# A change to a kernel

A Trainium2 kernel in raw Bass. Each change is traced through the code before it is run; then its result is given, and at the end why.

## The inputs

From the reference program:

~~~python
D_MODEL = 1024
BATCH = 1
SEQ = 512
DEPTH = 2
N_MIXERS = 2
N_CONV_LAYERS = (DEPTH + 1) // 2
N_ATTN_LAYERS = DEPTH // 2
CONV_WIDTH = 3
N_HEADS = 16
HEAD_DIM = D_MODEL // N_HEADS
GRID_W = 64
WIN_H_MAX = 8
WIN_W = 16
D_FF = 4 * D_MODEL
NORM_EPS = 1e-6
kernel_name = "hybrid_shortconv_natten2d_encoder"
_drawn_inputs = setup_inputs
def setup_inputs(seed: int = 0) -> dict:
    key = jax.random.key(seed)
    ks = jax.random.split(key, 16)
    d = D_MODEL
    f32 = jnp.float32
    nrm = lambda k, shp, s: jax.random.normal(k, shp, f32) * s
    return {
        "x": nrm(ks[0], (BATCH, SEQ, d), 1.0),
        "norm_mix": 1.0 + nrm(ks[1], (DEPTH, d), 0.05),
        "conv_w_in": nrm(ks[2], (N_CONV_LAYERS, d, 3 * d), d ** -0.5),
        "conv_w": nrm(ks[3], (N_CONV_LAYERS, CONV_WIDTH, d), CONV_WIDTH ** -0.5),
        "conv_w_out": nrm(ks[4], (N_CONV_LAYERS, d, d), d ** -0.5),
        "attn_w_qkv": nrm(ks[5], (N_ATTN_LAYERS, d, 3 * d), d ** -0.5),
        "attn_rpb": nrm(ks[6], (N_ATTN_LAYERS, N_HEADS, 2 * WIN_H_MAX - 1, 2 * WIN_W - 1), 0.5),
        "attn_w_o": nrm(ks[7], (N_ATTN_LAYERS, d, d), d ** -0.5),
        "norm_mlp": 1.0 + nrm(ks[8], (DEPTH, d), 0.05),
        "mlp_w_up": nrm(ks[9], (DEPTH, d, D_FF), d ** -0.5),
        "mlp_w_down": nrm(ks[10], (DEPTH, D_FF, d), D_FF ** -0.5),
        "norm_final": 1.0 + nrm(ks[11], (d,), 0.05),
    }
def setup_inputs(seed=0):
    import zlib
    import numpy as np
    out = dict(_drawn_inputs(seed))
    spreads = {}
    factors = {}
    for name, (base, spread) in spreads.items():
        noise = np.random.default_rng([zlib.crc32(name.encode()), seed]).standard_normal(out[name].shape)
        drawn = base * np.exp(spread * noise) if base else spread * noise
        out[name] = __import__('jax').numpy.asarray(drawn.astype(out[name].dtype))
    for name, factor in factors.items():
        out[name] = (out[name] * factor).astype(out[name].dtype)
    return out
~~~

## The kernel

This version passes the check below. Parts that the changes do not touch are left out, as marked.

~~~python
import concourse.bass as bass
from concourse import mybir
from contextlib import ExitStack
P = 128
D = 1024
SEQ = 512
KT = D // P
HEADS = 16
HD = D // HEADS
ROWS, GW, WIN = 8, 64, 16
CHUNKS = 4
EPS = 1e-6
# ... lines 13 to 19 left out
W_WO = W_QK + 16
W_MLP1 = W_WO + 14
W_END = W_MLP1 + MLP_UNITS
# ... lines 23 to 45 left out
def mlp_first(n, c):
    return (W_MLP1 if n else W_MLP0) + (22 + 28 * (c - 1) if c else 0)
# ... lines 48 to 93 left out
def ring_of(w):
    if w < W_OUT:
        return w
    for first, at in ((W_MLP0, W_OUT), (W_MLP1, W_OUT + 52)):
        if first <= w < first + 8:
            return at + w - first
    if W_V <= w < W_MLP1:
        return W_OUT + 8 + w - W_V
    return None
# ... lines 103 to 106 left out
def part_of(w):
    if W_V <= w < W_V + 16 and w - W_V not in (4, 5):
        at = w - W_V
        name = [p for p, first in V_UNIT.items() if first == at - at % 2][0]
        return 0, PART[name], at % 2
    if W_WO <= w < W_MLP1:
        return 1, PART[WO_ORDER[(w - W_WO) // 2]], (w - W_WO) % 2
    return None
UNIT_OF_RING = [w for w in range(W_END) if ring_of(w) is not None]
# ... lines 116 to 136 left out
def encoder(nc, x, x_tok, wave, weights, blocks, sevens, small, gains, rpb, out):
# ... lines 138 to 140 left out
    with ctx:
# ... lines 142 to 157 left out
        ones = sb("ones", [P, P])
        ident = sb("ident", [P, P])
        tok = sb("tok", [P, 5, 4])
        sqa = sb("sqa", [P, 4, 2, 4])
        nrm = sb("nrm", [P, 6, 4])
# ... lines 163 to 305 left out
        chain = sem("chain")
# ... lines 307 to 310 left out
        std_ready = sem("std_ready")
# ... lines 312 to 333 left out
        sq_acc = sem("sq_acc")
        rms_ready = sem("rms_ready")
# ... lines 336 to 380 left out
            return (y_in[role], 16 * q) if q else (y_first[role], 16)
        def source(w):
            r = ring_of(w)
            if r is not None:
                return raw_all[:, D * (r % 4):D * (r % 4 + 1)], raw_in[r % 4], 16 * (r // 4)
            q = [t for t in range(N_MATRIX) if MATRIX[t][0] <= w < MATRIX[t][0] + 14][0]
            pos, u = divmod(w - MATRIX[q][0], 2)
            name = MATRIX[q][1][pos]
            role, there, count = {"P1": ("Y11", *loaded(q, "Y11")), "P2": ("Y21", *loaded(q, "Y21")),
                                  "P3": ("Y22", *loaded(q, "Y22")), "P5": ("Y12", t_sum, 2 * q + 1),
                                  "P6": ("T2", t_sum, 2 * q + 2), "P7": ("Y11", t3_in, 16 * (q + 1)),
                                  "P4": ("Y21", t4_in, 16 * (q + 1))}[name]
            return room[ROOMS[q][role]][:, D * u:D * (u + 1)], there, count
        def a_place(n, half):
            return KT + 2 * KT * (n - 1) + KT * half
        def x_count(tc, pos):
            return {"P1": 4, "P2": 12, "P6": 15, "P5": 16}.get(order_of(tc)[pos], 13 + pos)
        def pos_of(tc, name):
            return order_of(tc).index(name)
        def block_count(tc, name):
            order = order_of(tc)
            return {"P4": 1, "P1": 2, "P5": 3, "P6": 4, "P2": 5, order[4]: 6}.get(name, 7)
        def block_source(tc, pos):
            return X_BLOCK[{"P1": "X11", "P2": "X12", "P4": "X22", "P5": "X22", "P7": "X21", "P6": "X11",
                            "P3": "X12"}[order_of(tc)[pos]]]
        block = ctx.enter_context(nc.Block())
        @block.sync
        def _(sp):
            sp.dma_start(par[:], small).then_inc(par_in, 16)
            for k in range(KT):
                sp.dma_start(xT[:, k, :], x[k]).then_inc(x_in[k], 16)
                if k:
                    sp.dma_start(raw_all[:, 4 * P * k:4 * P * (k + 1)], wave[k]).then_inc(first_in[k], 16)
            plain = [w for w in UNIT_OF_RING if part_of(w) is None]
            def ring_source(r):
                w = UNIT_OF_RING[r]
                if part_of(w) is None:
                    return weights[plain.index(w)]
                i, part, u = part_of(w)
                at = slice(D * u, D * u + D)
                return sevens[i, Y_ROLES.index(part)][:, at] if part in Y_ROLES else t_dram[i][int(part[1]) - 1][:, at]
            def load_ring(first, last):
                for r in range(first, last):
                    sp.wait_ge(w_split, UNIT_OF_RING[r - 4] + 1)
                    if UNIT_OF_RING[r] in (W_V, W_WO):
                        sp.wait_ge(t_made[0 if UNIT_OF_RING[r] == W_V else 1], 16 * 4)
                    sp.dma_start(raw_all[:, D * (r % 4):D * (r % 4 + 1)], ring_source(r)).then_inc(raw_in[r % 4], 16)
                    if r == 16:
                        sp.wait_ge(ssq_added, KT - 1)
                        for t in range(4):
                            sp.dma_start(xs[:, t, :], x_tok[t]).then_inc(xs_in, 16)
            def load_matrix(q, roles=LOAD_ORDER):
                before = {at: role for role, at in ROOMS[q - 1].items()}
                for role in roles:
                    was = before[ROOMS[q][role]]
                    if q == SEQ_ATTN:
                        sp.wait_ge(pv_done, 2 * KT)
                        sp.wait_ge(s_lo["S4"], 2)
                    elif was != "free":
                        sp.wait_ge(w_split, part_end(q - 1, LAST_USE[was]))
                    elif q in (2, SEQ_ATTN + 1):
                        sp.wait_ge(x_lo, 19 * by_unit(1 if q == 2 else CHUNKS + 1) + 16)
                    else:
                        sp.wait_ge(w_split, part_end(q - 2, "P4"))
                    if was == "T2" and q != SEQ_ATTN:
                        sp.wait_ge(t3_in, 16 * q)
                        sp.wait_ge(t4_in, 16 * q)
                    sp.dma_start(room[ROOMS[q][role]], blocks[q, Y_ROLES.index(role)]).then_inc(y_in[role], 16)
            load_ring(4, W_OUT + 4)
            load_matrix(1)
            load_ring(W_OUT + 4, W_OUT + 8)
# ... lines 452 to 458 stand in the diff
                load_ring(ends[i], ends[i + 1])
            for q in range(SEQ_ATTN + 1, N_MATRIX):
                load_matrix(q)
            sp.wait_ge(out_act, 1)
            sp.dma_start(out[1], xn[1]).then_inc(stored, 16)
            sp.wait_ge(out_act, 2)
            sp.dma_start(out[0], xn[0]).then_inc(stored, 16)
            sp.wait_ge(out_act, 3)
            sp.dma_start(out[2][:, 512:D], xn[2][:, 512:D]).then_inc(stored, 16)
            for t in (2, 3):
                sp.wait_ge(out_ready, t - 1)
                sp.dma_start(out[t][:, 0:512], xn[t][:, 0:512]).then_inc(stored, 16)
            sp.wait_ge(stored, 16 * 5)
        @block.gpsimd
        def _(pool):
            def add_sums(q):
                at = ROOMS[q]
                pool.wait_ge(t_sum, 2 * q + 2)
                pool.wait_ge(w_split, part_end(q, "P1"))
                pool.dma_start(room[at["Y11"]], room[at["T2"]], accum_op=ALU.add).then_inc(t3_in, 16)
                pool.wait_ge(w_split, part_end(q, "P2"))
                pool.dma_start(room[at["Y21"]], room[at["T2"]], accum_op=ALU.add).then_inc(t4_in, 16)
            def load_bias(j):
                if j > 1:
                    pool.wait_ge(s_free, 2 * (j - 1))
                pool.dma_start(head_bias[j % 2], bias_dram[:, 2 * j:2 * j + 2, :]).then_inc(bias_in[j % 2], 16)
            pool.memset(ones[:], 1.0).then_inc(const_ready, 1)
            pool.memset(ident[:], 0.0).then_inc(const_ready, 1)
            pool.wait_ge(const_ready, 2)
            pool.affine_select(out=ident[:], in_=ident[:], compare_op=ALU.not_equal, fill=1.0, base=0,
                               pattern=[[-1, P]], channel_multiplier=1).then_inc(const_ready, 1)
            pool.memset(zp, 0.0).then_inc(pad_zero, 1)
            pool.memset(sqa[:], 0.0).then_inc(sqa_zero, 1)
            pool.memset(masked, MASKED).then_inc(masks, 1)
            pool.wait_ge(ssq_added, KT - 1)
            for r in range(ROWS):
                pool.dma_start(rows_dram[:, r, :, :], rpb[:, :, 7 - r:15 - r]).then_inc(rows_in, 16)
            pool.wait_ge(masks, 1)
            for j in range(KT):
                pool.dma_start(bias_dram[:, 2 * j:2 * j + 2, :], masked.rearrange("p (h k) -> p h k", h=2)
                               ).then_inc(masked_out, 16)
            for role in LOAD_ORDER:
                pool.dma_start(room[ROOMS[0][role]], blocks[0, Y_ROLES.index(role)]).then_inc(y_first[role], 16)
            pool.dma_start(gb[:], gains).then_inc(gb_in, 16)
            pool.wait_ge(rows_in, 16 * ROWS)
            pool.wait_ge(masked_out, 16 * KT)
            for c in range(WIN):
                for blk in (0, 1, 3):
                    col = WIN * blk + c
                    start = min(max(col - WIN // 2, 0), GW - WIN)
                    at, first = start - KEYS[blk][0], start - col + WIN - 1
                    dst = bias_dram[8 * c:8 * c + 8, :, BIAS_AT[blk] + 8 * at:BIAS_AT[blk] + 8 * at + 128]
                    src = rows_dram[:, :, first:first + WIN, :].rearrange("h r c k -> r h (c k)")
                    pool.dma_start(dst, src).then_inc(tiles_in, 16)
            def negative_in(i, u):
                pool.dma_start(negated[2 * i + u], sevens[i, 3 * u]).then_inc(seven_in[2 * i + u], 16)
            def t_copies(i):
                for t, role in ((0, "Y12"), (2, "Y11"), (3, "Y21")):
                    pool.dma_start(t_dram[i][t], sevens[i, Y_ROLES.index(role)]).then_inc(t_copied, 16)
            def t1_made(i):
                pool.wait_ge(t_copied, 16 * 3 * (i + 1))
                pool.wait_ge(negatives, 2 * i + 1)
                pool.dma_start(t_dram[i][0], negated[2 * i], accum_op=ALU.add).then_inc(t_made[i], 16)
            def t2_stored(i):
                pool.wait_ge(negatives, 2 * i + 2)
                pool.dma_start(t_dram[i][1], negated[2 * i + 1]).then_inc(t_stored, 16)
            def t2_made(i):
                pool.wait_ge(t_stored, 16 * (i + 1))
                pool.wait_ge(t_made[i], 16)
                pool.dma_start(t_dram[i][1], t_dram[i][0], accum_op=ALU.add).then_inc(t_made[i], 16)
            def t34_made(i):
                pool.wait_ge(t_made[i], 16 * 2)
                for t in (2, 3):
                    pool.dma_start(t_dram[i][t], t_dram[i][1], accum_op=ALU.add).then_inc(t_made[i], 16)
            negative_in(0, 0)
            t_copies(0)
            t1_made(0)
            pool.wait_ge(t_made[0], 16)
            negative_in(0, 1)
            add_sums(0)
            t2_stored(0)
            t2_made(0)
# ... lines 541 to 550 stand in the diff
            load_bias(1)
            t1_made(1)
            t2_stored(1)
            t2_made(1)
            pool.memset(v_shift[3][HD:P, :], 0.0).then_inc(shift_zero, 1)
            pool.wait_ge(v_add, 4)
            for half in range(2):
                f = slice(512 * half, 512 * half + 512)
                for s in range(4):
                    if s:
                        pool.dma_start(v_shift[s - 1][HD:P, f], v_tile[s][0:HD, f]).then_inc(v_in[half], 16)
                    pool.dma_start(v_shift[s][0:HD, f], v_tile[s][HD:P, f]).then_inc(v_in[half], 16)
            t34_made(1)
            for j in range(2, KT):
                load_bias(j)
            for q in range(SEQ_ATTN, N_MATRIX):
                add_sums(q)
            last = N_SECOND - 1
            pool.wait_ge(gb_in, 16)
            pool.wait_ge(xb_lo, 7 * by_block(last) + 7)
            for t in range(2):
                pool.wait_ge(adds, adds_after(last, "P2") - 1 + t)
                pool.tensor_tensor(xg[t][:, 0:512], xs[:, t, 0:512], gb[:, 0:512], ALU.mult).then_inc(xg_ready, 1)
            pool.wait_ge(adds, adds_after(last, "P3"))
            pool.wait_ge(rms_ready, 7)
            for t in (1, 0):
                pool.tensor_tensor(xg[t][:, 512:D], xs[:, t, 512:D], gb[:, 512:D], ALU.mult).then_inc(xg_ready, 1)
            for t in range(2):
                pool.wait_ge(adds, adds_after(last, "P7") - 3 + t)
                pool.tensor_tensor(xw[t], xs[:, 2 + t, 512:D], gb[:, 512:D], ALU.mult).then_inc(xw_ready, 1)
        @block.tensor
        def _(pe):
            def three(dst, sh, sl, mh, ml, start, stop, again=False):
                nc.tensor.matmul(dst, sh, mh, start=start, stop=False, skip_group_check=again)
                nc.tensor.matmul(dst, sh, ml, start=False, stop=False, skip_group_check=again)
                return nc.tensor.matmul(dst, sl, mh, start=False, stop=stop, skip_group_check=again)
            def unit(w, b, half=None, ready=None, ks=range(KT)):
                wh, wl = first_form(wh_all, w), first_form(wl_all, w)
                cols = slice(0, SEQ) if half is None else slice(256 * half, 256 * half + 256)
                pe.wait_ge(w_split, w + 1)
                for k in ks:
                    if ready is not None:
                        pe.wait_ge(a_ready, ready + max(k + 1, 2))
                    last = three(bank[b][:, cols], wh[:, k, :], wl[:, k, :], a_h[:, k, cols], a_l[:, k, cols],
                                 k == 0, k == KT - 1, half is not None)
                if half != 0 and KT - 1 in ks:
                    last.then_inc(unit_done, 1)
            def transposes(n, half):
                for t in range(2):
                    pe.wait_ge(xn_odd if t else xn_even, 2 * (n - 1) + half + 1)
                    for k in range(KT):
                        b = norm_banks(n, half)[k // 2]
                        at = 256 * (k % 2) + P * t
                        last = nc.tensor.transpose(bank[b][:, at:at + P], xn[2 * half + t][:, P * k:P * k + P], ident[:])
                        if t and k % 2:
                            last.then_inc(tr_done, 1)
            def second(tc):
                order = order_of(tc)
                for pos, name in enumerate(order):
                    w = second_first(tc) + 2 * pos
                    b = first_bank(tc, name)
                    if name == "P1":
                        pe.wait_ge(adds, adds_before(tc))
                        if tc == 0:
                            pe.wait_ge(h_ready, 6)
                        elif tc in BY_UNIT:
                            pe.wait_ge(relu_done, 8 * (by_unit(tc) - 1) + 6)
                        else:
                            pe.wait_ge(c_sum, 3 * by_block(tc) + 1)
                    if name == "P5" and tc == 0:
                        pe.wait_ge(h_ready, 8)
                    if name == "P5" and tc not in BY_UNIT:
# ... lines 623 to 789 left out
            for _ in range(11):
                nc.tensor.matmul(bank[5][:, 0:P], ones[:], ident[:], start=True, stop=True)
# ... lines 792 to 801 left out
            for k in range(1, KT):
# ... lines 803 to 814 left out
                if k == KT - 2:
                    pe.wait_ge(ssq_added, KT - 1)
                    for t in range(4):
                        last = nc.tensor.matmul(sums[:, t:t + 1], ssq[:, P * t:P * t + P], ones[:, 0:1],
# ... lines 819 to 821 left out
            nc.tensor.matmul(spread[:], ones[:], diag, start=True, stop=True).then_inc(spread_done, 1)
# ... lines 823 to 899 left out
            pe.wait_ge(w_split, W_MLP1)
# ... lines 901 to 909 left out
        def _(act):
# ... lines 911 to 938 left out
            def root(n, half):
                act.wait_ge(var_ready, 1 + 2 * (n - 1) + half + 1)
                at = slice(2 * half, 2 * half + 2)
                nc.scalar.activation(nrm[:, 2, at], nrm[:, 1, at], ACT.Sqrt).then_inc(std_ready, 1)
            def normalised(n, t):
                act.wait_ge(rms_ready, 2 * (n - 1) + t // 2 + 1)
                nc.scalar.activation(xn[t], xs[:, t, :], ACT.Copy, scale=nrm[:, 5, t:t + 1]).then_inc(xn_even, 1)
            def last_root(t):
                act.wait_ge(var_ready, 9)
                act.wait_ge(sq_acc, sum(SQ_PER) - 1 + t)
                nc.scalar.activation(nrm[:, 2, 2 + t:3 + t], sqa[:, 3, 0, 2 + t:3 + t], ACT.Sqrt, scale=1.0 / D,
                                     bias=nrm[:, 0, 2 + t:3 + t]).then_inc(std_ready, 1)
            def last_result(t):
                act.wait_ge(xw_ready, t + 1)
                act.wait_ge(rms_ready, 8 + t)
                nc.scalar.activation(xn[2 + t][:, 512:D], xw[t], ACT.Copy, scale=nrm[:, 5, 2 + t:3 + t]).then_inc(out_act, 1)
# ... lines 955 to 1013 left out
            def second(tc):
# ... lines 1015 to 1042 left out
                else:
                    act.wait_ge(xg_ready, 3)
                    act.wait_ge(rms_ready, 7)
                    nc.scalar.activation(xn[1], xg[1], ACT.Copy, scale=nrm[:, 5, 1:2]).then_inc(out_act, 1)
# ... lines 1047 to 1053 left out
                for t in range(2):
                    act.wait_ge(adds, adds_after(tc, "P7") + t + 1)
                    squares(n, 2 + t, 0)
                    if n == 4:
                        last_root(t)
                        if t == 0:
                            act.wait_ge(xg_ready, 4)
                            nc.scalar.activation(xn[0], xg[0], ACT.Copy, scale=nrm[:, 5, 0:1]).then_inc(out_act, 1)
# ... lines 1062 to 1093 left out
            nc.scalar.activation(tok[:, 4, :], ones[:, 0:4], ACT.Copy)
# ... lines 1095 to 1106 left out
            nc.scalar.activation(wh_all[:, 0, 0:512], raw_all[:, 0:512], ACT.Copy).then_inc(half_hi, 1)
            act.wait_ge(var_ready, 1)
            nc.scalar.activation(tok[:, 1, :], tok[:, 0, :], ACT.Sqrt).then_inc(std_ready, 1)
            act.wait_ge(unit_done, 1)
            nc.scalar.activation(wh_all[:, 0, 512:1024], raw_all[:, 512:1024], ACT.Copy).then_inc(w_hi, 1)
            for w in range(5, W_B + 4):
                hi(w)
            for m in range(KT):
                hi(W_B + m + 4)
                x_first(0, m)
                if m > 4:
                    x_sums(0, m - 5)
                if m == 3:
                    negate(0)
            second(0)
            mlp(0)
            def round_q(j):
                act.wait_ge(unit_done, qk_unit(j, 0) + 1)
                nc.scalar.activation(q_h, bank[q_bank(j)][:], ACT.Copy, scale=HD ** -0.5).then_inc(qk_hi, 1)
            def round_k(j):
                act.wait_ge(unit_done, qk_unit(j, 1) + 1)
                nc.scalar.activation(k_h, bank[k_bank(j)][:], ACT.Copy).then_inc(qk_hi, 1)
            def v_got(name, half, f):
                act.wait_ge(unit_done, W_V + V_UNIT[name] + 2)
                nc.scalar.activation(v_out(half, f), v_pair(name), ACT.Copy).then_inc(v_copy, 1)
            def v_round(i):
                act.wait_ge(v_sum, i + 1)
                nc.scalar.activation(v_part(("P5", "P6", "P3", "P7")[i], False), V_SUM[("S1", "S2", "S4", "S3")[i]],
                                     ACT.Copy).then_inc(v_hi, 1)
            hi(W_V + 5)
            v_got("P1", 0, 0)
            hi(W_V + 6)
            hi(W_V + 7)
            v_round(0)
            round_q(0)
            hi(W_V + 8)
            negate(2)
            round_k(0)
            hi(W_V + 9)
            negate(3)
            v_round(1)
            hi(W_V + 10)
            hi(W_V + 11)
            v_got("P4", 1, 0)
            v_round(2)
            hi(W_V + 12)
            hi(W_V + 13)
            v_got("P5", 1, 1)
            v_round(3)
            v_got("P6", 0, 1)
            hi(W_V + 14)
            hi(W_V + 15)
            for w in range(W_V + 16, W_V + 20):
                hi(w)
            for j in range(KT):
                def exps(half):
                    act.wait_ge(neg_ready, 2 * j + (half + 1))
                    for par_ in range(2):
                        for n in range(2):
                            t = prob[half][:, prob_at(half, par_, n)]
                            q = 2 * par_ + n
                            last = nc.scalar.activation(t, t, ACT.Exp, bias=stat[:, half, 1, q:q + 1],
                                                        accum_out=stat[:, half, 2, q:q + 1])
                    last.then_inc(exp_done, 1)
                def evacuate(half):
                    act.wait_ge(t_done, 2 * j + (half + 1))
                    nc.scalar.activation(probT[half][:, 0:512], tposed[0][:], ACT.Copy).then_inc(pt_ready, 1)
                def s3_round(k):
                    act.wait_ge(s3_ready, k + 1)
                    nc.scalar.activation(h_h[:, k, 0:256], s3_room[:, k, :], ACT.Copy).then_inc(s3_hi, 1)
                def s_round(name, ks):
                    nc.scalar.activation(s_part(name, False)[:, ks, :], s_raw[name][:, ks, :], ACT.Copy).then_inc(s_hi[name], 1)
# ... lines 1179 to 1184 stand in the diff
                hi(W_QK + 2 * j + 6)
                if 1 < j < 6:
                    s3_round(j - 2)
                evacuate(0)
                round_k(j + 1)
                evacuate(1)
                hi(W_QK + 2 * j + 7)
                act.wait_ge(pv_done, 2 * j + 2)
                if j < 4:
                    act.wait_ge(v_in[0], 16 * 7)
                    act.wait_ge(v_in[1], 16 * 7)
                    nc.scalar.activation(h_raw[:, j, :], attn_out[:], ACT.Copy).then_inc(raw_h, 1)
                    nc.scalar.activation(h_h[:, j, 256:512], attn_out[:, 256:512], ACT.Copy).then_inc(hh_hi, 1)
                else:
                    nc.scalar.activation(h_h[:, j, :], attn_out[:], ACT.Copy).then_inc(hh_hi, 1)
            hi(W_WO + 4)
            act.wait_ge(attn_free, 3)
            act.wait_ge(unit_done, W_WO)
            s_round("S2", slice(0, 3))
            evacuate(0)
            hi(W_WO + 5)
            s_round("S1", slice(0, 3))
            s_round("S4", slice(0, 3))
            hi(W_WO + 6)
            hi(W_WO + 7)
            evacuate(1)
            act.wait_ge(pv_done, 2 * KT - 1)
            nc.scalar.activation(h_h[:, KT - 1, 0:256], attn_out[:, 0:256], ACT.Copy).then_inc(hh_hi, 1)
            act.wait_ge(s2_last, 1)
            s_round("S2", slice(3, 4))
            s_round("S1", slice(3, 4))
            hi(W_WO + 8)
            act.wait_ge(pv_done, 2 * KT)
            nc.scalar.activation(h_h[:, KT - 1, 256:512], attn_last[:, 256:512], ACT.Copy).then_inc(hh_hi, 1)
            act.wait_ge(attn_free, 4)
            s_round("S4", slice(3, 4))
            for w in range(W_WO + 9, W_WO + 14):
                hi(w)
            act.wait_ge(adds, ADDS_WO + 12)
            squares(3, 0, None)
            squares(3, 1, None)
            root(3, 0)
            hi(W_WO + 14)
            normalised(3, 0)
            hi(W_WO + 15)
            a_round(3, 0)
            act.wait_ge(adds, ADDS_WO + 16)
            squares(3, 2, 0)
            squares(3, 3, 0)
            hi(W_WO + 16)
            for t in range(2):
                act.wait_ge(adds, ADDS_WO + 17 + t)
                squares(3, 2 + t, 1)
            root(3, 1)
            hi(W_WO + 17)
            normalised(3, 2)
            a_round(3, 1)
            mlp(1)
        @block.vector
        def _(dve):
            steps = [0]
            def link(instruction):
                steps[0] = steps[0] + 1
                instruction.then_inc(chain, 1)
                dve.wait_ge(chain, steps[0])
            def lo(w):
                if w >= W_END:
                    return
                s = w % SLOTS
                src, _, _ = source(w)
                dve.wait_ge(w_hi, w + 1)
# ... lines 1256 to 1297 left out
            def in_raw(i, name):
                link(nc.vector.tensor_tensor(sum_raw[i], u_part(name, False).bitcast(f32), u_part(name, True).bitcast(f32),
                                             ALU.add))
            def in_sums(n, i):
# ... lines 1302 to 1305 left out
                elif i == 1:
                    nc.vector.tensor_tensor(t1, t0, t1, ALU.add).then_inc(in_sum, 1)
                    link(nc.vector.tensor_tensor(t0, t0, u_part("P1", False).bitcast(f32), ALU.subtract))
# ... lines 1309 to 1341 left out
                elif i == 2:
                    dve.wait_ge(sb_ready, 4 * tb + 1)
                    nc.vector.tensor_tensor(x11, x11, x22, ALU.subtract).then_inc(sb_ready, 1)
                else:
                    dve.wait_ge(sb_ready, 4 * tb + 3)
                    nc.vector.tensor_tensor(x12, x12, x11, ALU.add).then_inc(sb_ready, 1)
            def up_seven(n, c):
                q, tb, tc = 7 * n + 2 * c, 3 * n + c - 1, 1 + CHUNKS * n + c
                first = MATRIX[q][0]
                for pos in range(7):
                    lo(first + 2 * pos + 3)
                    if c == 1 and pos == 0:
                        in_rest(n, 2)
                    if c == 1 and pos in (1, 2):
                        in_sums(n, 4 + pos)
                    if c == 1 and pos == 4:
                        in_rest(n, 3)
                    if pos == 5:
                        sums_of_y(q + 1, 1)
                    if pos == 6:
                        s_block(tc, 0)
                        s_block(tc, 1)
                        s_block(tc, 2)
                        x_block(tc, "P5")
                    if pos in (1, 4, 5):
                        dve.wait_ge(unit_done, first + 2 * pos + 2)
                        c_add(tb, {1: 0, 4: 1, 5: 2}[pos])
                    if pos == 3:
                        sums_of_y(q + 1, 0)
                    lo(first + 2 * pos + 4)
                    if pos == 2:
                        x_block(tc, "P4")
                    if pos == 5:
                        x_block(tc, "P1")
            def add(index, t, f, b):
                if index > 1:
                    dve.wait_ge(adds, index - 1)
                cols = slice(512 * f, 512 * f + 512)
                nc.vector.tensor_tensor(xs[:, t, cols], bank[b][:], xs[:, t, cols], ALU.add).then_inc(adds, 1)
            def evict(tc, pos):
                name = order_of(tc)[pos]
                if name == "P2" and tc not in ENDS:
                    return
                dve.wait_ge(unit_done, product_end(tc, pos))
                half, f = TARGET[name]
                b = FIRST_BANK[name]
                if tc not in ENDS:
                    before = adds_after(tc, name) - 2
                    if before > 0:
                        dve.wait_ge(adds, before)
                    dst = xs[:, 2 * half:2 * half + 2, 512 * f:512 * f + 512]
                    src = banks[:, 512 * b:512 * b + 1024].rearrange("p (t n) -> p t n", t=2)
                    nc.vector.tensor_tensor(dst, src, dst, ALU.add).then_inc(adds, 2)
                    return
                both = name == "P7"
                for t in range(2):
                    add(adds_after(tc, name) - (4 if both else 2) + t, 2 * half + t, f, b + t)
                if both:
                    for t in range(2):
                        add(adds_after(tc, name) - 2 + t, 2 + t, 0, b + t)
            def variance(n, half):
                before = sum(SQ_PER[:n - 1])
                if SQ_PER[n - 1] == 4:
                    dve.wait_ge(sq_acc, before + 2 * half + 2)
                else:
                    dve.wait_ge(sq_acc, before + (2 if half == 0 else 6))
                at = slice(2 * half, 2 * half + 2)
                link(nc.vector.tensor_tensor(nrm[:, 0, at], sqa[:, n - 1, 0, at], sqa[:, n - 1, 1, at], ALU.add))
                nc.vector.tensor_scalar(nrm[:, 1, at], nrm[:, 0, at], 1.0 / D, EPS, ALU.mult, ALU.add).then_inc(var_ready, 1)
            def last_variance(t):
                dve.wait_ge(var_ready, 9)
                dve.wait_ge(sq_acc, sum(SQ_PER) - 1 + t)
# ... lines 1414 to 1421 stand in the diff
                link(nc.vector.scalar_tensor_tensor(out=nrm[:, 4, at], in0=nrm[:, 4, at], scalar=-0.5, in1=nrm[:, 1, at],
                                                    op0=ALU.mult, op1=ALU.mult))
# ... lines 1424 to 1429 stand in the diff
                dve.wait_ge(gb_in, 16)
                nc.vector.scalar_tensor_tensor(out=xn[t][:, f], in0=xs[:, t, f], scalar=nrm[:, 5, t:t + 1], in1=gb[:, f],
                                               op0=ALU.mult, op1=ALU.mult).then_inc(out_ready, 1)
            def a_rest(n, half):
                at = slice(256 * half, 256 * half + 256)
                for k in range(KT):
                    dve.wait_ge(a_hi, a_place(n, half) + (k | 1) + 1)
                    src = bank[norm_banks(n, half)[k // 2]][:, 256 * (k % 2):256 * (k % 2) + 256]
                    nc.vector.scalar_tensor_tensor(out=a_l[:, k, at], in0=src, scalar=gain(n, k),
                                                   in1=a_h[:, k, at].bitcast(f32), op0=ALU.mult,
                                                   op1=ALU.subtract).then_inc(a_ready, 1)
            def second(tc):
                first, n = second_first(tc), {0: 1, CHUNKS: 2, 2 * CHUNKS: 4}.get(tc)
                order = order_of(tc)
                for pos in range(7 if n is None else 5):
                    lo(first + 2 * pos + 3)
                    if tc in BY_UNIT:
                        if pos == 0:
                            x_sums(tc, 3)
                        if tc and pos in (2, 3):
                            in_sums((tc - 1) // CHUNKS, pos + 1)
                    elif pos == 0:
                        x_block(tc, "P6")
                    elif pos == 1:
                        x_block(tc, "P2")
                        s_block(tc, 3)
                    elif pos < 4:
                        x_block(tc, order[pos + 2])
                    if pos == 5:
                        sums_of_y(seq_of(tc) + 1, 1)
                    evict(tc, pos)
                    if pos == (4 if tc in BY_UNIT else 3) and n is None:
                        sums_of_y(seq_of(tc) + 1, 0)
                    lo(first + 2 * pos + 4)
                    if tc in BY_UNIT:
                        if 1 <= pos < 3:
                            x_rest(tc, pos + 3)
                        if pos == pos_of(tc, "P6") + 1:
                            x_rest(tc, 6)
                if n is None:
                    return
                at = adds_after(tc, "P7")
                if n == 4:
                    lo(first + 13)
                variance(n, 0)
                if n < 4:
                    lo(first + 13)
                inverse_rms(n, 0)
                if n == 4:
                    evict(tc, 5)
                    dve.wait_ge(tile_done, 4)
                    add(at, 2, 0, 2)
# ... lines 1482 to 1493 stand in the diff
                lo(first + 14)
                evict(tc, 5)
                a_rest(n, 0)
                lo(first + 15)
                dve.wait_ge(tile_done, n)
                add(at, 2, 0, 2)
                dve.wait_ge(unit_done, first + 14)
                add(at + 1, 3, 0, 3)
                lo(first + 16)
                variance(n, 1)
                inverse_rms(n, 1)
                normalised(n, 3)
                lo(first + 17)
                if n == 2:
                    lo(first + 18)
                a_rest(n, 1)
            def mlp(n):
                tc = 1 + CHUNKS * n
                for m in range(KT):
                    w = up_unit(n, m)
                    dve.wait_ge(unit_done, w + 1)
                    if m:
                        lo(w + 3)
                    if 0 < m < 3:
                        sums_of_y(seq_of(tc), m - 1)
                    if m < 4:
                        x_first(tc, m)
                    else:
                        sums_of_x(tc, m)
                    if m > 4:
                        x_sums(tc, m - 5)
                    if m > 2:
                        in_sums(n, m - 3) if m < 6 else in_rest(n, m - 6)
                second(tc)
                for c in range(1, CHUNKS):
                    up_seven(n, c)
                    second(tc + c)
            def scaled(w, b, dst):
                dve.wait_ge(unit_done, w + 1)
                nc.vector.tensor_tensor(dst, bank[b][:], rstd, ALU.mult).then_inc(taken, 1)
            dve.wait_ge(par_in, 16)
            def add_square(k):
                dve.wait_ge(sq_done, k + 1)
                if k >= 4:
                    dve.wait_ge(ssq_added, k - 3)
                nc.vector.tensor_tensor(sqx[:, k % 2, :], sqx[:, k % 2, :], sqx[:, k, :], ALU.add).then_inc(ssq_added, 1)
            dve.wait_ge(piece_hi, 1)
            nc.vector.tensor_tensor(wave_l[:, :, 0, :], stage(0), wave_h[:, :, 0, :].bitcast(f32), ALU.subtract
                                    ).then_inc(piece_split, 1)
            for k in range(KT):
                dve.wait_ge(a_hi, k + 1)
                nc.vector.scalar_tensor_tensor(out=a_l[:, k, :], in0=xT[:, k, :], scalar=gain(0, k),
                                               in1=a_h[:, k, :].bitcast(f32), op0=ALU.mult,
                                               op1=ALU.subtract).then_inc(a_ready, 1)
                if k:
                    if k < 4:
                        dve.wait_ge(piece_hi, k + 1)
                    else:
                        dve.wait_ge(w_hi, k - 3)
                    nc.vector.tensor_tensor(wave_l[:, :, k, :], stage(k), wave_h[:, :, k, :].bitcast(f32), ALU.subtract
                                            ).then_inc(piece_split if k < 4 else w_split, 1)
                if k >= 3:
                    add_square(k - 1)
            add_square(KT - 1)
            dve.wait_ge(ssq_added, KT - 2)
            nc.vector.tensor_tensor(ssq, sqx[:, 0, :], sqx[:, 1, :], ALU.add).then_inc(ssq_added, 1)
            dve.wait_ge(half_hi, 1)
            nc.vector.tensor_tensor(wl_all[:, 0, 0:512], raw_all[:, 0:512], wh_all[:, 0, 0:512].bitcast(f32), ALU.subtract)
            dve.wait_ge(ssq_done, 1)
            nc.vector.tensor_scalar(tok[:, 0, :], sums, 1.0 / D, EPS, ALU.mult, ALU.add).then_inc(var_ready, 1)
            dve.wait_ge(std_ready, 1)
            link(nc.vector.reciprocal(tok[:, 2, :], tok[:, 1, :]))
            link(nc.vector.tensor_tensor(tok[:, 3, :], tok[:, 2, :], tok[:, 2, :], ALU.mult))
            link(nc.vector.scalar_tensor_tensor(out=tok[:, 3, :], in0=tok[:, 3, :], scalar=-0.5,
                                                in1=tok[:, 0, :], op0=ALU.mult, op1=ALU.mult))
            link(nc.vector.scalar_tensor_tensor(out=tok[:, 3, :], in0=tok[:, 3, :], scalar=1.5,
                                                in1=tok[:, 2, :], op0=ALU.add, op1=ALU.mult))
            for t in range(4):
                last = nc.vector.tensor_scalar(diag[:, P * t:P * t + P], ident[:], tok[:, 3, t:t + 1], None, ALU.mult)
# ... lines 1573 to 1580 left out
            for m in range(KT):
# ... lines 1582 to 1593 left out
                link(nc.vector.tensor_tensor(zp[:, 8:520], ev[0], ev[1], ALU.mult))
                nc.vector.tensor_copy(zp[:, 1:8], zp[:, 512:519])
                link(nc.vector.tensor_copy(zp[:, 520:527], zp[:, 9:16]))
                link(nc.vector.tensor_scalar(ev2[0], zp[:, 0:512], tap(0, m), None, ALU.mult))
                link(nc.vector.scalar_tensor_tensor(out=ev2[1], in0=zp[:, 8:520], scalar=tap(1, m),
                                                    in1=ev2[0], op0=ALU.mult, op1=ALU.add))
                link(nc.vector.scalar_tensor_tensor(out=ev2[0], in0=zp[:, 16:528], scalar=tap(2, m),
                                                    in1=ev2[1], op0=ALU.mult, op1=ALU.add))
                link(nc.vector.tensor_tensor(hraw[:, m, :], ev2[0], rstd, ALU.mult))
            dve.wait_ge(masked_out, 16 * KT)
            for m in range(KT):
                w = W_B + m
                dve.wait_ge(unit_done, w + 1)
                nc.vector.tensor_tensor(hraw[:, m, :], bank[w % 4][:], hraw[:, m, :], ALU.mult).then_inc(h_ready, 1)
# ... lines 1608 to 1619 left out
            def soft_scores(half, j):
# ... lines 1621 to 1634 left out
                nc.vector.tensor_scalar(stat[:, half, 1, :], stat[:, half, 0, :], -1.0, None,
                                        ALU.mult).then_inc(neg_ready, 1)
            def normalise(half, j):
                done = 2 * j + (half + 1)
                dve.wait_ge(exp_done, done)
                nc.vector.reciprocal(stat[:, half, 3, :], stat[:, half, 2, :]).then_inc(inv_ready, 1)
                dve.wait_ge(inv_ready, done)
                for par_ in range(2):
                    for n in range(2):
                        t = prob[half][:, prob_at(half, par_, n)]
                        q = 2 * par_ + n
                        last = nc.vector.tensor_scalar(t, t, stat[:, half, 3, q:q + 1], None, ALU.mult)
# ... lines 1647 to 1650 left out
            def take_q(j):
                dve.wait_ge(qk_hi, 2 * j + 1)
                nc.vector.scalar_tensor_tensor(out=q_l, in0=bank[q_bank(j)][:], scalar=HD ** -0.5, in1=q_h.bitcast(f32),
                                               op0=ALU.mult, op1=ALU.subtract).then_inc(taken, 1)
# ... lines 1655 to 1662 left out
            def x_raw(i, name):
                link(nc.vector.tensor_tensor(v_raw[i], x_quarter(name, False).bitcast(f32),
# ... lines 1665 to 1708 left out
            def s1_sum(k):
                link(nc.vector.tensor_tensor(s_raw["S1"][:, k, :], attn_out[:, 0:256], s_raw["S1"][:, k, :], ALU.add))
# ... lines 1711 to 1725 left out
            def input_sums(j):
# ... lines 1727 to 1733 left out
                else:
                    h_rest(j, slice(0, 512))
                    s1_sum(j - 4)
                    link(s2_sum(j - 4))
# ... lines 1738 to 1812 left out
            inverse_rms(3, 0)
# ... lines 1814 to 1822 left out
            dve.wait_ge(unit_done, W_MLP1)
# ... lines 1824 to 1826 left out
            inverse_rms(3, 1)
# ... lines 1828 to 1880 left out
~~~

## The check

Each version is built for the chip and then run in the instruction-level simulator with its race detector on. The run must end, and the outputs must be finite and agree with the reference within bounds. A version can fail by a data race, a semaphore race, a deadlock, NaN or inf, wrong values, a read of memory that it has not written, or a refusal by the build. The simulator fills memory that was never written with NaN and refuses most reads of bytes that still belong to an earlier tile. The race detector takes semaphore waits and drains, with what follows from them, as order. Queue order serves between TensorE's matmuls and transposes, except in the row-tile case below; on another engine it does not order a compute instruction's write after an earlier compute instruction's read, whatever the distance. It also counts as data races, when nothing orders them, two engines on one PSUM bank and 32-partition quadrant, reads included; two matmuls from different row tiles of one tiling mode into one bank and quadrant; and two Pool instructions in which different Q7 cores both read or both write the same 16 partitions, the cores being counted from each operand's start partition. A wait on an engine's compute instruction covers its earlier compute instructions. Most reads of SBUF or PSUM bytes last written under another tensor's name are refused, padding included.

## Change 1, to the kernel above

~~~diff
--- before.py
+++ after.py
@@ -452,7 +452,7 @@
             for q in range(2, SEQ_ATTN):
                 load_matrix(q)
             sp.wait_ge(unit_done, MATRIX[SEQ_ATTN - 1][0])
-            ends = [ring_of(W_MLP1) + i for i in (-2, 0, 1, 3, 8)]
+            ends = [ring_of(W_MLP1) + i for i in (0, 1, 2, 3, 8)]
             load_ring(W_OUT + 8, ends[0])
             for i, role in enumerate(LOAD_ORDER):
                 load_matrix(SEQ_ATTN, (role,))
@@ -541,10 +541,11 @@
             t34_made(0)
             for q in range(1, SEQ_ATTN):
                 add_sums(q)
+                if q == 1:
+                    t_copies(1)
             pool.wait_ge(w_split, second_first(CHUNKS) + 14)
             negative_in(1, 0)
             negative_in(1, 1)
-            t_copies(1)
             pool.wait_ge(tiles_in, 16 * 3 * WIN)
             pool.wait_ge(tr_done, 16)
             load_bias(0)
@@ -1179,6 +1180,7 @@
                 exps(0)
                 exps(1)
                 if j == KT - 1:
+                    nc.scalar.activation(tok[:, 4, :], ones[:, 0:4], ACT.Sqrt)
                     break
                 act.wait_ge(s_done, 2 * j + 2)
                 round_q(j + 1)
@@ -1414,8 +1416,9 @@
                 at = slice(2 + t, 3 + t)
                 link(nc.vector.scalar_tensor_tensor(out=nrm[:, 1, at], in0=sqa[:, 3, 0, at], scalar=1.0 / D,
                                                     in1=nrm[:, 0, at], op0=ALU.mult, op1=ALU.add))
-            def inverse_rms(n, half, at=None):
-                at = at or slice(2 * half, 2 * half + 2)
+                link(nc.vector.tensor_scalar(nrm[:, 4, at], nrm[:, 1, at], -0.5, None, ALU.mult))
+            def inverse_rms(n, half):
+                at = slice(2 * half, 2 * half + 2)
                 dve.wait_ge(std_ready, 1 + 2 * (n - 1) + half + 1)
                 link(nc.vector.reciprocal(nrm[:, 3, at], nrm[:, 2, at]))
                 link(nc.vector.tensor_tensor(nrm[:, 4, at], nrm[:, 3, at], nrm[:, 3, at], ALU.mult))
@@ -1424,6 +1427,15 @@
                 nc.vector.scalar_tensor_tensor(out=nrm[:, 5, at], in0=nrm[:, 4, at], scalar=1.5, in1=nrm[:, 3, at],
                                                op0=ALU.add, op1=ALU.mult).then_inc(rms_ready, 1)
                 dve.wait_ge(rms_ready, 2 * (n - 1) + half + 1)
+            def last_inverse(t):
+                at = slice(2 + t, 3 + t)
+                dve.wait_ge(std_ready, 8 + t)
+                link(nc.vector.reciprocal(nrm[:, 3, at], nrm[:, 2, at]))
+                link(nc.vector.scalar_tensor_tensor(out=nrm[:, 4, at], in0=nrm[:, 3, at], scalar=nrm[:, 3, at],
+                                                    in1=nrm[:, 4, at], op0=ALU.mult, op1=ALU.mult))
+                nc.vector.scalar_tensor_tensor(out=nrm[:, 5, at], in0=nrm[:, 4, at], scalar=1.5, in1=nrm[:, 3, at],
+                                               op0=ALU.add, op1=ALU.mult).then_inc(rms_ready, 1)
+                dve.wait_ge(rms_ready, 8 + t)
             def normalised(n, t):
                 nc.vector.tensor_scalar(xn[t], xs[:, t, :], nrm[:, 5, t:t + 1], None, ALU.mult).then_inc(xn_odd, 1)
             def result(t, f=slice(0, D)):
@@ -1482,12 +1494,12 @@
                     dve.wait_ge(sq_acc, sum(SQ_PER) - 2)
                     nc.vector.tensor_scalar(nrm[:, 0, 2:4], sqa[:, 3, 1, 2:4], 1.0 / D, EPS, ALU.mult, ALU.add).then_inc(var_ready, 1)
                     last_variance(0)
-                    inverse_rms(n, 1, slice(2, 3))
+                    last_inverse(0)
                     dve.wait_ge(unit_done, first + 14)
                     add(at + 1, 3, 0, 3)
                     result(2, slice(0, 512))
                     last_variance(1)
-                    inverse_rms(n, 2, slice(3, 4))
+                    last_inverse(1)
                     result(3, slice(0, 512))
                     return
                 normalised(n, 1)
~~~

### Trace

1. The diff, hunk by hunk.
 - Sync queue: `ends` goes from ring offsets (-2, 0, 1, 3, 8) to (0, 1, 2, 3, 8) relative to `ring_of(W_MLP1)`; touches `raw_all` ring slots, `raw_in`, `room`, `y_in`, waits on `w_split`, `pv_done`, `s_lo["S4"]`.
 - Pool queue: `t_copies(1)` moves from after `negative_in(1, 1)` to after `add_sums(1)`; touches `t_dram[1][0,2,3]`, `t_copied`.
 - Scalar queue: a new activation `Sqrt` into `tok[:, 4, :]` from `ones[:, 0:4]` at j = 7 before `break`.
 - Vector: `last_variance` gains a linked write of `nrm[:, 4, at]`; `inverse_rms` loses `at`.
 - Vector: new `last_inverse(t)` using `nrm` rows 2, 3, 4, 5, `std_ready`, `rms_ready`.
 - Vector: the last block calls `last_inverse(0)` and `(1)`.

2. Ring bounds. `ring_of(W_MLP1)`: W_MLP1 is in the second pair, giving W_OUT + 52. The V/QK/WO arm gives W_OUT + 8 + w - W_V for W_V <= w < W_MLP1, so the last WO unit is ring W_OUT + 51, and the eight W_MLP1 units are W_OUT + 52..59. Old ends: +50, 52, 53, 55, 60; new ends: 52, 53, 54, 55, 60. All rings from W_OUT + 8 to W_OUT + 60 are still covered once: first `load_ring(W_OUT+8, ends[0])`, then each role loads ends[i]..ends[i+1], four roles. The count of LOAD_ORDER is four (five ends), unchanged. No ring is lost or doubled.

3. Could the new interleaving deadlock? Ring r waits `w_split >= UNIT_OF_RING[r-4] + 1`. Rings +50 and +51 (WO units 12 and 13) wait for WO units 8 and 9 split; they now issue before the first matrix role. The first role waits `pv_done >= 16` and `s_lo["S4"] >= 2`. Does the compute reaching pv_done = 16 depend on later sync loads? Formerly first role followed +49; now it follows +51, which needs the split of WO+9. On the scalar queue, `hi(W_WO + 8)` precedes `act.wait_ge(pv_done, 2 * KT)`, the KT-1 evacuation from `attn_last` and `s_round("S4", slice(3, 4))`; `hi(W_WO + 9)` follows in the loop. So ring +51 waits for hi(W_WO+9) and its lo, which come after S4's rounding. These need rings up to W_WO+9 = +47, already issued. So WO+8 and WO+9 split depends on nothing that sync has yet to issue, unless splitting needs units from the matrix; it does not, as WO units are all in the ring. WO+9 needs only a free slot, i.e. consumption of earlier units by the tensor engine. Units W_WO onward use `sevens` and `t_dram[1]` parts in ring data, in hand. Closed.

4. Now the later ones: role 0, then ring +52 (W_MLP1+0) needs split of ring +48 = WO+10; role 1, then +53 needs WO+11; role 2, then +54 needs WO+12; role 3, then +55..59 needs WO+13 and MLP1 0..3. The split of WO+12 needs ring +50, issued. The split of MLP1 units 0..3 needs rings +52..55, issued one by one before. Old order: role 1 preceded +53, +54; role 2 preceded +55... so role 2 now waits a little less or more, with no wait on the matrix by the ring. The matrix first used by `sums_of_y` in mlp(1), after units of MLP1 m = 1; `sums_of_y(seq_of(tc), 0)` stands in vector order after `lo(w+3)` = lo(W_MLP1 + 4). Sync ring +56 (MLP1+4) waits split of MLP1+0, early. By then all roles are issued, since +55..59 follow role 3, and hence the vector gets its data. Closed.

5. `t_copies(1)` earlier: three DRAM to DRAM copies into `t_dram[1][t]`, sources `sevens` (input). `t_dram[1]` has no earlier writer or reader; index i separates it from `t_dram[0]`. `t_copied` reaches 48 from i = 0, awaited in `t1_made(0)` as `16 * 3 * 1` before this point, since Pool waits there. So increments of i = 1 cannot mix with the first wait; the second wait is 96, all six. A DMA increment order among them needs no more. Readers: `t1_made(1)` waits 96. `t_copied` has no other printed user.

6. Is SEQ_ATTN > 1, so `q == 1` occurs? Mlp 0 has chunks 1..3 with up and second matrices, q = 7n + 2c and `seq_of`; `SEQ_ATTN` near 7. `range(1, SEQ_ATTN)` contains 1. Good: exactly once.

7. The scalar dummy: `tok[:, 4, :]` was written once earlier by `Copy` on the same engine (line 1094). `tok` is [P, 5, 4], index 4 in range. A write after a write on one engine: does queue order suffice for the detector? The check says that on another engine queue order does not order a write after an earlier read; nothing printed reads row 4. For write after write, the earlier one completed long ago: ACT made later increments, e.g. `std_ready` with vector waiting, then `hi` units whose completion ACT waits through `unit_done`. A wait on an engine's compute instruction covers its earlier compute instructions, so ACT's wait on `unit_done` (resting on `w_split`, resting on `w_hi`) transitively covers it. Reading `ones` needs const_ready; the earlier `ones[:, 0:4]` read is followed by ones reads elsewhere; `ones` is memset once and never rewritten in printed lines. Sqrt of 1.0 is finite. Legal.

8. Table state: sqrt switches set, and `Copy` is filler in every set per the Trainium skill's ScalarE page; loads are placed by the compiler. Later ops are Copy, Relu, squares, Sqrt; no more Exp after `exps(1)` at j = 7. Fine.

9. `last_variance(t)` new line writes `nrm[:, 4, at]` with -0.5·v, v = nrm[1]. nrm[1] write is linked before it, so ordered. Earlier reads of nrm[4, 2:4]: the prior `inverse_rms(3, 1)` final op reads row 4, and DVE then waits `rms_ready >= 2*2+1+1 = 6`, covering it. For `inverse_rms(4, 0)`, columns 0:2. Good.

10. `last_inverse(t)` semaphore values. Old: `inverse_rms(4, 1, ...)` waited `std_ready >= 1 + 6 + 2 = 9`; `inverse_rms(4, 2)` waited 10, with rms waits 8 and 9. New: `std_ready >= 8 + t`, that is 8 and 9. Count of std_ready: the first tok root gives 1; roots n = 1..3, two halves each, give 6, total 7; n = 4 half 0 gives 8; `last_root(0)` gives 9, `last_root(1)` 10. So the new wait of 8 is already met by `inverse_rms(4, 0)`, whose own wait is 1+6+0+1 = 8. The new wait is one short: `last_root(0)` is not awaited.

11. Is there another order between `last_root(t)` writing `nrm[:, 2, 2+t]` and the reciprocal reading it? Vector's waits before it: `var_ready` 9, `sq_acc` sum-1+t, which the preceding squares on ACT supply, not the root itself. `chain` is vector only. The reciprocal for t = 0 reads nrm[2, 2] while ACT, after the same sq_acc, writes it. For t = 1, waiting 9 covers root 0 only, and `add(at + 1)` and `result` wait on tensor work, gb_in and adds. Nothing covers root 1.

12. rms waits: `rms_ready` counts vector increments, inverse_rms(4,0) makes 7, then 8 and 9 as `8 + t`. Correct; those match ACT's `last_result`. Operands of `scalar_tensor_tensor` with a [P,1] scalar are legal; (recip·recip)·(-0.5v) is the old value, +1.5 times recip.

13. Weighing: the sync, Pool and Scalar changes close. The vector reciprocal reads `nrm[:, 2, 2:3]` with `std_ready` one too low on every schedule, so the access is unordered with ACT's Sqrt write: a data race. Timing could also leave a stale, finite std from norm 3 and wrong results, but the race detector meets the unordered pair first. Forecast: a data race on `nrm` row 2.

Verdict before the run: it fails with a data race (chance of passing: 4 in 100).

### Result

The version failed with a data race.

~~~text
RaceCondition: Single-core race (core 0)
READ(nrm) without proper synchronization with prior op WRITE(nrm) which is Activation instruction #741, but this READ is only synchronized with Activation instructions through #740.
Prior Instruction I-9263 : ACT Activation wait:S[sq_acc]>=23 out=[dt.float32@nrm_set+10:[[24, 128], [1, 1]]] in=[dt.float32@sqa_set+26:[[32, 128], [1, 1]], dt.float32@nrm_set+2:[[24, 128], [1, 1]], 0.0009765625, 0] func=ActivationFunctionType.Sqrt  update:S[std_ready]++1
Current Instruction I-11543 : DVE Reciprocal wait:S[std_ready]>=8 out=[dt.float32@nrm_set+14:[[24, 128], [1, 1]]] in=[dt.float32@nrm_set+10:[[24, 128], [1, 1]]]  update:S[chain]++1
~~~

## Trying a fix

Steps 10 and 11 found this: the DVE Reciprocal waits std_ready >= 8, already reached by root(4, 0), while ACT's Sqrt, instruction #741, writes nrm_set+10, row 2 column 2, and brings 9. The repair must wait for 9 + t; t = 1 has the same slip.

~~~diff
--- before.py
+++ after.py
@@ -1430,5 +1430,5 @@
             def last_inverse(t):
                 at = slice(2 + t, 3 + t)
-                dve.wait_ge(std_ready, 8 + t)
+                dve.wait_ge(std_ready, 9 + t)
                 link(nc.vector.reciprocal(nrm[:, 3, at], nrm[:, 2, at]))
                 link(nc.vector.scalar_tensor_tensor(out=nrm[:, 4, at], in0=nrm[:, 3, at], scalar=nrm[:, 3, at],
~~~

Waits of 9 and 10 cover last_root(0) and last_root(1), as the old inverse_rms calls did. No deadlock follows: those roots need only var_ready 9 and the sq_acc counts that last_variance awaits too. The rms_ready waits 8 + t remain right, and row 4 is written and read through chain waits. The reported read comes near the end, so a hidden second fault has little room, although left-out lines leave some doubt. Chance of passing: 95 in 100.

The patched version passed the check.

The pass confirms the thresholds of 9 and 10; the patched version was not run on a chip. The patch cures the fault, adds no order beyond the removed calls' and keeps the whole change; no run tested the other hunks alone. In the forecast, "need only" is false: `last_root(1)` also stands on ACT's queue behind `act.wait_ge(xg_ready, 4)` and the `adds` waits. These resolve, and the patched version ran to its end, so no deadlock follows.

## Why change 1 failed

A wait on a counting semaphore orders a read after a write only if its count includes an increment by the writing instruction, or one that is ordered after it. The Trainium skill's architecture page gives the ground: engines run in parallel and synchronize only through semaphores. Before the change, `1 + 2 * (n - 1) + half + 1` gave 9 and 10 for halves 1 and 2. A chip could read norm 3's old deviation, so the hazard is real there (not run).

The trace in hindsight. The forecast was right, by the reported cause: step 10 found the short count, and step 11 ruled out any other order. Step 4 is false in "role 1 preceded +53, +54; role 2 preceded +55": from the old `ends`, role 1 directly preceded ring +52, role 2 preceded +53 and +54, and role 3 preceded +55 to +59. Roles 1 and 2 therefore now come one ring later, never earlier; the finding of no deadlock stands. "`SEQ_ATTN` near 7" in step 6 is a guess, its definition being left out; `range` containing 1 is all it needed. Step 3 is false in "WO+9 needs only a free slot": by its own earlier sentences, `hi(W_WO + 9)` also stands on ACT's queue behind `act.wait_ge(pv_done, 2 * KT)`, `act.wait_ge(attn_free, 4)` and the last rounding of S4. Steps 3 and 7 rest partly on left-out lines. The patched version keeps the sync, Pool and ACT changes and passed, which settles those doubts for the simulator.

To carry over. When a shared helper is split into a special-case copy with hand-written semaphore thresholds, evaluate the old formula at the removed calls and compare each new threshold with the count that its own producer reaches.
